# A change to a kernel

A Trainium2 kernel in Tile for eight cores. Each change is traced through the code before it is run; then its result is given, and at the end why.

## The inputs

From the reference program:

~~~python
D_MODEL = 1024
BATCH = 1
SEQ = 2048
DEPTH = 1
DEC_BATCH = 1
DEC_SEQ = 2048
PAST_LEN = 128
HEAD_DIM = 64
A_HEADS = 8
A_KV_HEADS = 2
A_GROUP = A_HEADS // A_KV_HEADS
B_HEADS = 8
A_WIDTH = A_HEADS * HEAD_DIM
A_KV_WIDTH = A_KV_HEADS * HEAD_DIM
B_WIDTH = B_HEADS * HEAD_DIM
MIX_WIDTH = A_WIDTH + B_WIDTH
WINDOW = 128
A_BLOCK = 128
ROT_DIM = HEAD_DIM // 4
ROPE_THETA = 500000.0
GRID_W = 64
NA_ROWS_MAX = 8
NA_COLS = 16
NA_COL_BLOCK = 16
NA_KEY_COLS = 32
NA_N_COL_BLOCKS = GRID_W // NA_COL_BLOCK
PLE_DIM = 256
EPS = 1e-6
IN_WIDTHS = (A_WIDTH, A_KV_WIDTH, A_KV_WIDTH, A_WIDTH, B_WIDTH, B_WIDTH, B_WIDTH, B_WIDTH)
IN_WIDTH = sum(IN_WIDTHS)
IN_SPLITS = [int(v) for v in np.cumsum(IN_WIDTHS)[:-1]]
kernel_name = 'hymba_style_window_gqa_neighbourhood_encoder'
_drawn_inputs = setup_float32
def setup_float32(seed: int = 0) -> dict:
    key = jax.random.key(0)
    ks = jax.random.split(key, 16)
    f32 = jnp.float32
    nrm = jax.random.normal
    return {
        'x_prompt': nrm(ks[0], (BATCH, SEQ, D_MODEL), f32),
        'x_sample': nrm(ks[1], (DEC_BATCH, DEC_SEQ, D_MODEL), f32),
        'p_prompt': nrm(ks[2], (DEPTH, BATCH, SEQ, PLE_DIM), f32),
        'p_sample': nrm(ks[3], (DEPTH, DEC_BATCH, DEC_SEQ, PLE_DIM), f32),
        'norm_w': 1.0 + 0.02 * nrm(ks[4], (DEPTH, D_MODEL), f32),
        'w_in': nrm(ks[5], (DEPTH, D_MODEL, IN_WIDTH), f32) * D_MODEL ** -0.5,
        'q_norm_a': 1.0 + 0.02 * nrm(ks[6], (DEPTH, HEAD_DIM), f32),
        'k_norm_a': 1.0 + 0.02 * nrm(ks[7], (DEPTH, HEAD_DIM), f32),
        'sink_a': 0.5 * nrm(ks[8], (DEPTH, A_HEADS), f32),
        'q_norm_b': 1.0 + 0.02 * nrm(ks[9], (DEPTH, HEAD_DIM), f32),
        'k_norm_b': 1.0 + 0.02 * nrm(ks[10], (DEPTH, HEAD_DIM), f32),
        'rpb_b': 0.1 * nrm(ks[11], (DEPTH, B_HEADS, 2 * NA_ROWS_MAX - 1, 2 * NA_COLS - 1), f32),
        'w_out': nrm(ks[12], (DEPTH, MIX_WIDTH, D_MODEL), f32) * MIX_WIDTH ** -0.5,
        'w_ple': nrm(ks[13], (DEPTH, PLE_DIM, D_MODEL), f32) * PLE_DIM ** -0.5,
        'w_ple_gate': nrm(ks[14], (DEPTH, D_MODEL, D_MODEL), f32) * D_MODEL ** -0.5,
    }
def setup_float32(seed=0):
    import zlib
    import numpy as np
    out = dict(_drawn_inputs(seed))
    spreads = {}
    factors = {'norm_w': 8.0,
     'q_norm_a': 8.0,
     'k_norm_a': 8.0,
     'sink_a': 8.0,
     'q_norm_b': 8.0,
     'k_norm_b': 8.0,
     'rpb_b': 8.0,
     'p_prompt': 3.543,
     'p_sample': 3.551,
     'w_ple': 3.537,
     'w_ple_gate': 5.069}
    for name, (base, spread) in spreads.items():
        noise = np.random.default_rng([zlib.crc32(name.encode()), seed]).standard_normal(out[name].shape)
        drawn = base * np.exp(spread * noise) if base else spread * noise
        out[name] = jnp.asarray(drawn.astype(out[name].dtype))
    for name, factor in factors.items():
        out[name] = (out[name] * factor).astype(out[name].dtype)
    return out
def setup_inputs():
    return {k: jnp.asarray(v).astype(jnp.bfloat16) for k, v in setup_float32(0).items()}
~~~

## The kernel

This version passes the check below.

~~~python
import numpy as np
import ml_dtypes
from contextlib import ExitStack
import concourse.bass as bass
import concourse.tile as tile
from concourse import mybir
from concourse.libnrt import (
    PhysicalAddress,
    get_dma_mask_from_physical,
    logical_to_physical_core_id,
)
BF = mybir.dt.bfloat16
F32 = mybir.dt.float32
HF = mybir.dt.float16
ACT = mybir.ActivationFunctionType
ALU = mybir.AluOpType
AX = mybir.AxisListType
NEG = -1e30
EPS = 1e-6
COLS = (384, 512, 512, 384)
VAR = (0, 1, 1, 2)
ROWS = (4, 8, 0, 12)
PIECES = ((0, 0, 1024), (1, 0, 512), (1, 512, 1024), (2, 0, 512), (2, 512, 1024)) + tuple((3, a, a + 256) for a in range(0, 1024, 256))
def input_shard_spec():
    return {}
def _tables():
    bf = ml_dtypes.bfloat16
    ident = np.eye(128, dtype=np.float32).astype(bf)
    inv = np.power(500000.0, -np.arange(0, 16, 2, dtype=np.float64) / 16.0)
    rope = np.zeros((8, 128, 4, 2, 16), np.float32)
    amask = np.full((8, 128, 3, 384), NEG, np.float32)
    bm = [np.full((8, 128, w), NEG, np.float32) for w in (384, 512, 384)]
    p = np.arange(128)
    for core in range(8):
        c = core % 4
        for j in range(4):
            pos = 512 * c + j * 128 + p
            ang = pos[:, None] * inv[None, :]
            rope[core, :, j, 0, :8] = np.cos(ang)
            rope[core, :, j, 0, 8:] = np.cos(ang)
            rope[core, :, j, 1, :8] = -np.sin(ang)
            rope[core, :, j, 1, 8:] = np.sin(ang)
        for v, j in enumerate((0, 1, 3)):
            q = 512 * c + 128 * j + p[:, None]
            k = 512 * c + 128 * (j - 1) + np.arange(384)[None, :]
            ok = (np.abs(k - q) <= 128) & (k >= 0) & (k < 2048)
            amask[core, :, v][ok] = 0.0
        rr, cc = p // 16, p % 16
        row = 8 * c + rr
        rs = np.clip(row - 4, 0, 24)[:, None]
        for v, n in enumerate((0, 1, 3)):
            ri, ci = [], []
            for s in (n, n + 1):
                c0, w = (0, 8) if s == 0 else ((56, 8) if s == 4 else (16 * s - 8, 16))
                for d in range(4):
                    ri.append(np.repeat(ROWS[d] + np.arange(4), w))
                    ci.append(np.tile(c0 + np.arange(w), 4))
            kr = (8 * c - 4 + np.concatenate(ri))[None, :]
            kc = np.concatenate(ci)[None, :]
            cs = np.clip(16 * n + cc - 8, 0, 48)[:, None]
            ok = (kr >= rs) & (kr < rs + 8) & (kc >= cs) & (kc < cs + 16)
            bm[v][core][ok] = 0.0
    bmask = np.concatenate(bm, axis=2)
    return (
        ident,
        rope.reshape(8 * 128, -1),
        amask.reshape(8 * 128, -1).astype(bf),
        bmask.reshape(8 * 128, -1).astype(bf),
    )
def kernel(tc, ins, outs):
    nc = tc.nc
    V, S, G, T, Y = nc.vector, nc.scalar, nc.gpsimd, nc.tensor, nc.sync
    pid = nc.partition_id()
    ident_np, rope_np, amask_np, bmask_np = _tables()
    ident_d = nc.inline_tensor(ident_np, name="c_ident")
    identh_d = nc.inline_tensor(ident_np.astype(np.float16), name="c_identh")
    rope_d = nc.inline_tensor(rope_np, name="c_rope")
    amask_d = nc.inline_tensor(amask_np, name="c_amask")
    bmask_d = nc.inline_tensor(bmask_np, name="c_bmask")
    xs = (ins["x_prompt"][0], ins["x_sample"][0])
    ps = (ins["p_prompt"][0, 0], ins["p_sample"][0, 0])
    w_in = ins["w_in"][0]
    stags = [nc.dram_tensor(f"stag{p}", [8, 128, b - a], BF)[:, :, :] for p, (_, a, b) in enumerate(PIECES)]
    rp = nc.dram_tensor("rp", [1, 136 + 3720 + 136], BF)[:, :]
    ud = nc.dram_tensor("ud", [16, 128, 32], BF)[:, :, :]
    with ExitStack() as es:
        pool = lambda name, bufs: es.enter_context(tc.sbuf_pool(name=name, bufs=bufs))
        psum = lambda name, bufs: es.enter_context(tc.psum_pool(name=name, bufs=bufs))
        cst = pool("cst", 1)
        big = pool("big", 1)
        xp = pool("xp", 2)
        sm = pool("sm", 4)
        wk = pool("wk", 2)
        fp = pool("fp", 4)
        sp = pool("sp", 4)
        pp = pool("pp", 4)
        pp2 = pool("pp2", 2)
        spp = psum("spp", 2)
        mmp = psum("mmp", 3)
        ptp = psum("ptp", 2)
        opp = psum("opp", 1)
        cidx = pid % 4
        def by_seq(emit):
            with tc.If(pid < 4) as cmp:
                emit(0)
            with cmp.Else():
                emit(1)
        def hand(name, dims):
            return bass.AP(tensor=ins[name], offset=0, ap=dims)
        warm = sm.tile([128, 1], F32, name="ss")
        V.memset(warm[:], 0.0)
        S.activation(out=warm[:], in_=warm[:], func=ACT.Sqrt)
        xn = big.tile([128, 4, 1024], BF, name="xg")
        def load_x(s):
            for j0, j1 in ((0, 1), (1, 2), (2, 3), (3, 4)):
                Y.dma_start(
                    out=xn[:, j0:j1, :],
                    in_=xs[s][bass.ds(cidx * 512 + 128 * j0, 128 * (j1 - j0)), :].rearrange("(j p) d -> p j d", p=128),
                )
        by_seq(load_x)
        nwb = xp.tile([128, 1024], BF, name="x2T")
        S.dma_start(out=nwb[:], in_=hand("norm_w", [[0, 128], [1, 1024]]))
        identh = cst.tile([128, 128], HF, name="identh")
        G.dma_start(out=identh[:], in_=identh_d[:, :])
        def wload(name, c0, n, eng, tag=None):
            tl = big.tile([128, 8, n], BF, name=tag or name)
            src = w_in.rearrange("(k p) n -> p k n", p=128)
            for h in range(2):
                eng.dma_start(out=tl[:, 4 * h : 4 * h + 4, :], in_=src[:, 4 * h : 4 * h + 4, c0 : c0 + n])
            return tl
        w_kva = wload("w_kva", 512, 256, Y)
        rope_t = cst.tile([128, 4, 2, 16], F32, name="rope_t")
        Y.dma_start(out=rope_t[:].rearrange("p a b c -> p (a b c)"), in_=rope_d[bass.ds(pid * 128, 128), :])
        def bcast(name, n):
            tl = cst.tile([128, n], BF, name=name + "_b")
            G.dma_start(out=tl[:], in_=hand(name, [[0, 128], [1, n]]))
            return tl
        qnw = bcast("q_norm_a", 64)
        knw = bcast("k_norm_a", 64)
        sinkb = bcast("sink_a", 8)
        aw = cst.tile([128, 2], BF, name="aw")
        bw = cst.tile([128, 2], BF, name="bw")
        V.memset(aw[:], 1.0)
        def wcols(tl, names, d0):
            for i, nm in enumerate(names):
                for h in range(2):
                    Y.dma_start(out=tl[64 * h + d0 : 64 * h + 64, i : i + 1], in_=bass.AP(tensor=ins[nm], offset=d0, ap=[[1, 64 - d0], [1, 1]]))
        rpt = cst.tile([128, 136], BF, name="rpt")
        V.memset(rpt[:], 0.0)
        Y.dma_start(out=rp[:, 0:136], in_=rpt[0:1, :])
        Y.dma_start(out=rp[:, 3856:3992], in_=rpt[0:1, :])
        Y.dma_start(out=rp[:, 136:3856], in_=hand("rpb_b", [[0, 1], [1, 3720]]))
        w_qa = wload("w_qa", 0, 512, Y)
        wcols(aw, ("q_norm_a", "k_norm_a"), 16)
        amask = cst.tile([128, 3, 384], BF, name="amask")
        Y.dma_start(out=amask[:].rearrange("p a b -> p (a b)"), in_=amask_d[bass.ds(pid * 128, 128), :])
        w_ga = wload("w_ga", 768, 512, Y)
        ident = cst.tile([128, 128], BF, name="ident")
        Y.dma_start(out=ident[:], in_=ident_d[:, :])
        Y.dma_start(
            out=ud.rearrange("c g u -> g c u"),
            in_=bass.AP(tensor=rp.tensor, offset=136 - 4 * 31 + 7, ap=[[31, 128], [-1, 16], [1, 32]]),
        )
        w_kvb = wload("w_kvb", 1792, 1024, Y, "w1024")
        R = big.tile([128, 8, 512], BF, name="ro")
        for rr in range(8):
            Y.dma_start(out=R[16 * rr : 16 * rr + 16, :, :], in_=bass.AP(tensor=ud.tensor, offset=32 * (7 - rr), ap=[[4096, 16], [480, 8], [1, 512]]))
        bmask = big.tile([128, 1280], BF, name="bmp")
        Y.dma_start(out=bmask[:], in_=bmask_d[bass.ds(pid * 128, 128), :])
        wcols(bw, ("q_norm_b", "k_norm_b"), 0)
        w_qgb = big.tile([128, 8, 1024], BF, name="w1024b")
        wsrc = w_in.rearrange("(k p) n -> p k n", p=128)
        Y.dma_start(out=w_qgb[:, :, 0:512], in_=wsrc[:, :, 1280:1792])
        Y.dma_start(out=w_qgb[:, :, 512:1024], in_=wsrc[:, :, 2816:3328])
        wl = {}
        wl["w_ple"] = big.tile([128, 2, 1024], BF, name="w_ple")
        Y.dma_start(out=wl["w_ple"][:], in_=ins["w_ple"][0].rearrange("(k p) n -> p k n", p=128))
        wqk = cst.tile([128, 1], F32, name="wqk")
        wqka = cst.tile([128, 1], F32, name="wqka")
        sink = cst.tile([128, 8], F32, name="sink")
        nsink = cst.tile([128, 8], F32, name="nsink")
        cw = cst.tile([128, 4, 2, 16], F32, name="cw")
        sw = cst.tile([128, 4, 2, 16], F32, name="sw")
        def fold(out, cols):
            V.tensor_tensor(out=out[:], in0=cols[:, 0:1], in1=cols[:, 1:2], op=ALU.mult)
            V.tensor_scalar(out=out[:], in0=out[:], scalar1=0.125, scalar2=None, op0=ALU.mult)
        def prep():
            V.tensor_copy(out=sink[:], in_=sinkb[:])
            for i, wn in ((1, knw), (0, qnw)):
                wv = wn[:, 0:16].unsqueeze(1).to_broadcast([128, 4, 16])
                G.tensor_tensor(out=cw[:, :, i, :], in0=rope_t[:, :, 0, :], in1=wv, op=ALU.mult)
                for b in range(2):
                    wv2 = wn[:, 8 - 8 * b : 16 - 8 * b].unsqueeze(1).to_broadcast([128, 4, 8])
                    G.tensor_tensor(out=sw[:, :, i, 8 * b : 8 * b + 8], in0=rope_t[:, :, 1, 8 * b : 8 * b + 8], in1=wv2, op=ALU.mult)
        Tb = [cst.tile([128, 8, w], BF, name=f"T{v}") for v, w in enumerate((384, 512, 384))]
        def load_tok(dst, src):
            def emit(s):
                for rr in range(8):
                    Y.dma_start(
                        out=dst[16 * rr : 16 * rr + 16, :, :],
                        in_=src[s][bass.ds(cidx * 512 + 64 * rr, 64), :].rearrange("(n c) d -> c n d", c=16),
                    )
            by_seq(emit)
        def build_tables():
            R4 = R[:].rearrange("p h (i u) -> p h i u", u=32)
            for v, mo in ((0, 0), (1, 384), (2, 896)):
                off = 0
                for half in range(2):
                    w = 8 if (v, half) in ((0, 0), (2, 1)) else 16
                    u0 = 8 if (v, half) == (0, 0) else 16 * half
                    for d in range(4):
                        sl = slice(off, off + 4 * w)
                        G.tensor_tensor(
                            out=Tb[v][:, :, sl].rearrange("p h (r u) -> p h r u", u=w),
                            in0=R4[:, :, ROWS[d] : ROWS[d] + 4, u0 : u0 + w],
                            in1=bmask[:, mo + off : mo + off + 4 * w].rearrange("p (r u) -> p r u", u=w).unsqueeze(1).to_broadcast([128, 8, 4, w]),
                            op=ALU.add,
                        )
                        off += 4 * w
                        yield
        hTq = big.tile([128, 8, 512], HF, name="hTq")
        hTk = big.tile([128, 8, 512], HF, name="hTk")
        hTn = big.tile([128, 8, 512], HF, name="hx")
        kT = big.tile([128, 4, 4, 256], HF, name="kT")
        vo = big.tile([128, 3, 512], BF, name="vo")
        vh = big.tile([128, 3, 512], BF, name="vh")
        ve = big.tile([128, 2, 512], BF, name="ve")
        kva = big.tile([128, 6, 2, 128], HF, name="kva")
        qaT = big.tile([128, 4, 2, 512], HF, name="qaT")
        qbT = big.tile([128, 4, 2, 512], HF, name="qbT")
        def zero(eng, qz):
            eng.memset(qz[0:64, :, 1, :], 0.0)
            eng.memset(qz[64:128, :, 0, :], 0.0)
        nhalf = cst.tile([128, 8], F32, name="nhalf")
        V.memset(nhalf[:], -0.5)
        zt = cst.tile([128, 1], F32, name="zt")
        epst = cst.tile([128, 1], F32, name="epst")
        V.memset(epst[:], EPS)
        def rstd(out, ssq, width, early):
            if early:
                S.activation(out=out, in_=ssq, func=ACT.Sqrt, bias=epst[:])
                V.reciprocal(out=out, in_=out)
            else:
                V.tensor_scalar(out=out, in0=ssq, scalar1=EPS, scalar2=None, op0=ALU.add)
                G.tensor_tensor(out=out, in0=out, in1=nhalf[:, 0:width], op=ALU.pow)
        def norm_x(n):
            ss = sm.tile([128, 1], F32, name="ss")
            pj = xp.tile([128, 1024], BF, name="y")
            S.activation(out=pj[:], in_=xn[:, n, :], func=ACT.Square, scale=1.0 / 32.0, accum_out=ss[:])
            rs = sm.tile([128, 1], F32, name="rs")
            rstd(rs[:], ss[:], 1, True)
            yield
            h = xp.tile([128, 1024], HF, name="h")
            V.scalar_tensor_tensor(out=h[:], in0=xn[:, n, :], scalar=rs[:], in1=nwb[:], op0=ALU.mult, op1=ALU.mult)
            pt = ptp.tile([128, 8, 128], HF, name="pt")
            for k in range(8):
                T.transpose(pt[:, k, :], h[:, 128 * k : 128 * k + 128], identh[:])
            yield
            if n in (0, 3):
                V.tensor_copy(out=hTn[:, :, 128 * n : 128 * n + 128], in_=pt[:])
            else:
                S.copy(out=hTn[:, :, 128 * n : 128 * n + 128], in_=pt[:])
            yield
        def permute_k(n):
            for r in (2 * n, 2 * n + 1):
                src = hTn[:, :, 64 * r : 64 * r + 64]
                G.tensor_copy(out=hTk[:, :, 128:512].rearrange("p k (s r c) -> p k s r c", r=8, c=16)[:, :, :, r, :], in_=src[:, :, 8:56].rearrange("p k (s c) -> p k s c", c=16))
                G.tensor_copy(out=hTk[:, :, 0:128].rearrange("p k (e r c) -> p k e r c", e=2, c=8)[:, :, :, r, :], in_=src.rearrange("p k (e c) -> p k e c", c=8)[:, :, 0:8:7, :])
        def permute_q(n):
            for r in (2 * n, 2 * n + 1):
                src = hTn[:, :, 64 * r : 64 * r + 64]
                G.tensor_copy(out=hTq[:].rearrange("p k (n r c) -> p k n r c", n=4, c=16)[:, :, :, r, :], in_=src.rearrange("p k (n c) -> p k n c", c=16))
        def proj(hT, t, w, c0, n, wide=False):
            ps_ = spp.tile([128, 512], F32, name="s") if wide else mmp.tile([128, 512], F32, name="mm")
            for k in range(8):
                T.matmul(ps_[:, 0:n], hT[:, k, 128 * t : 128 * t + 128], w[:, k, c0 : c0 + n], start=(k == 0), stop=(k == 7))
            return ps_
        def sum_rstd(sq, nh, early):
            ss = sm.tile([128, 8], F32, name="hss")
            V.reduce_sum(out=ss[:, 0:nh], in_=sq[:, 0 : nh * 64].rearrange("p (h d) -> p h d", d=64), axis=AX.X)
            rs = sm.tile([128, 8], F32, name="hrs")
            rstd(rs[:, 0:nh], ss[:, 0:nh], nh, early)
            return rs
        def head_rstd(ps_, nh):
            sq = wk.tile([128, 512], BF, name="sq")
            S.activation(out=sq[:, 0 : nh * 64], in_=ps_[:, 0 : nh * 64], func=ACT.Square, scale=0.125)
            return sum_rstd(sq, nh, False)
        def apply_rstd(out, ps_, rs, nh):
            V.tensor_tensor(
                out=out.rearrange("p (h d) -> p h d", d=64),
                in0=ps_[:, 0 : nh * 64].rearrange("p (h d) -> p h d", d=64),
                in1=rs[:, 0:nh].unsqueeze(2).to_broadcast([128, nh, 64]),
                op=ALU.mult,
            )
        def b_v(s):
            vp = proj(hTk, s, w_kvb, 512, 512)
            if s:
                S.copy(out=vo[:, s - 1, :], in_=vp[:])
            else:
                S.copy(out=ve[0:64, 0, :], in_=vp[0:64, :])
                S.copy(out=ve[0:64, 1, :], in_=vp[64:128, :])
        def b_k(s):
            kp = proj(hTk, s, w_kvb, 0, 512)
            rs = head_rstd(kp, 8)
            kn = wk.tile([128, 512], HF, name="kn")
            apply_rstd(kn[:], kp, rs, 8)
            def tail():
                pt = ptp.tile([128, 8, 128], HF, name="pt")
                for i in range(4):
                    T.transpose(pt[:, i, :], kn[:, 128 * i : 128 * i + 128], identh[:])
                if s:
                    V.tensor_copy(out=kT[:, 0:2, :, 64 * s - 32 : 64 * s + 32], in_=pt[:, 0:4, :].rearrange("p i (d c) -> p d i c", d=2))
                else:
                    for e in range(2):
                        V.tensor_copy(
                            out=kT[:, 0:2, :, 224 * e : 224 * e + 32],
                            in_=pt[:, 0:4, 64 * e : 64 * e + 64].rearrange("p i (d c) -> p d i c", d=2),
                        )
            return tail
        def silu_gate(out, ps_):
            th = fp.tile([128, 512], F32, name="f")
            S.activation(out=th[:], in_=ps_[:], func=ACT.Tanh, scale=0.5, bias=zt[:])
            V.scalar_tensor_tensor(out=out, in0=th[:], scalar=1.0, in1=ps_[:], op0=ALU.add, op1=ALU.mult)
        def rope_apply(t4, cv, sv, shape):
            a, b = shape
            ta = sm.tile([128, 8, 16], F32, name="ta")
            tb = sm.tile([128, 8, 16], F32, name="tb")
            ta4 = ta[:, 0 : a * b, :].rearrange("p (a b) d -> p a b d", a=a)
            tb4 = tb[:, 0 : a * b, :].rearrange("p (a b) d -> p a b d", a=a)
            V.tensor_tensor(out=ta4, in0=t4[:, :, :, 0:16], in1=cv(0, 16), op=ALU.mult)
            for h in range(2):
                V.tensor_tensor(out=tb4[:, :, :, 8 * h : 8 * h + 8], in0=t4[:, :, :, 8 - 8 * h : 16 - 8 * h], in1=sv(8 * h, 8 * h + 8), op=ALU.mult)
            V.tensor_tensor(out=t4[:, :, :, 0:16], in0=ta4, in1=tb4, op=ALU.add)
        def a_kv(g):
            kvp = (spp if g else mmp).tile([128, 512], F32, name="s" if g else "mm")
            for t in range(2):
                for k in range(8):
                    T.matmul(kvp[:, 256 * t : 256 * t + 256], hTn[:, k, 128 * (2 * g + t) : 128 * (2 * g + t) + 128], w_kva[:, k, :], start=(k == 0), stop=(k == 7))
            kv2 = kvp[:].rearrange("p (t x) -> p t x", t=2)
            S.copy(out=kva[:, 2 * g + 1 : 2 * g + 3, 1, :], in_=kv2[:, :, 128:256])
            sq = wk.tile([128, 512], BF, name="sq")
            S.activation(out=sq[:, 0:256].rearrange("p (t x) -> p t x", t=2), in_=kv2[:, :, 0:128], func=ACT.Square, scale=0.125)
            yield
            rs = sum_rstd(sq, 4, True)
            yield
            kb = wk.tile([128, 256], HF, name="kb")
            kb4 = kb[:].rearrange("p (t h d) -> p t h d", t=2, h=2)
            V.tensor_tensor(
                out=kb4,
                in0=kv2[:, :, 0:128].rearrange("p t (h d) -> p t h d", h=2),
                in1=rs[:, 0:4].rearrange("p (t h) -> p t h", t=2).unsqueeze(3).to_broadcast([128, 2, 2, 64]),
                op=ALU.mult,
            )
            rope_apply(
                kb4,
                lambda x, y: cw[:, 2 * g : 2 * g + 2, 1, x:y].unsqueeze(2).to_broadcast([128, 2, 2, y - x]),
                lambda x, y: sw[:, 2 * g : 2 * g + 2, 1, x:y].unsqueeze(2).to_broadcast([128, 2, 2, y - x]),
                (2, 2),
            )
            yield
            pt = ptp.tile([128, 8, 128], HF, name="pt")
            for t in range(2):
                T.transpose(pt[:, t, :], kb[:, 128 * t : 128 * t + 128], identh[:])
            S.copy(out=kva[:, 2 * g + 1 : 2 * g + 3, 0, :], in_=pt[:, 0:2, :])
            yield
        def a_q(j):
            early = j in (1, 2)
            qp = proj(hTn, j, w_qa, 0, 512, j in (2, 3))
            sq = wk.tile([128, 512], BF, name="sq")
            S.activation(out=sq[:], in_=qp[:], func=ACT.Square, scale=0.125)
            yield
            rq = sum_rstd(sq, 8, early)
            yield
            qb_ = wk.tile([128, 512], HF, name="kn")
            V.tensor_tensor(
                out=qb_[:].rearrange("p (i a d) -> p a i d", a=2, d=64),
                in0=qp[:].rearrange("p (a i d) -> p a i d", a=2, d=64),
                in1=rq[:].rearrange("p (a i) -> p a i", a=2).unsqueeze(3).to_broadcast([128, 2, 4, 64]),
                op=ALU.mult,
            )
            rope_apply(
                qb_[:].rearrange("p (i a d) -> p i a d", a=2, d=64),
                lambda x, y: cw[:, j, 0, x:y].unsqueeze(1).unsqueeze(1).to_broadcast([128, 4, 2, y - x]),
                lambda x, y: sw[:, j, 0, x:y].unsqueeze(1).unsqueeze(1).to_broadcast([128, 4, 2, y - x]),
                (4, 2),
            )
            yield
            pt = ptp.tile([128, 8, 128], HF, name="pt")
            for i in range(4):
                T.transpose(pt[:, i, :], qb_[:, 128 * i : 128 * i + 128], identh[:])
            for a in range(2):
                sl = slice(64 * a, 64 * a + 64)
                S.activation(out=qaT[sl, :, a, 128 * j : 128 * j + 128], in_=pt[sl, 0:4, :], func=ACT.Copy, scale=wqka[sl])
            yield
        def a_g(j, gab):
            gp = proj(hTn, j, w_ga, 0, 512)
            silu_gate(gab[:, j, :], gp)
        def b_q(n):
            qp = proj(hTq, n, w_qgb, 0, 512)
            rq = head_rstd(qp, 8)
            qn = wk.tile([128, 512], HF, name="kn")
            apply_rstd(qn[:], qp, rq, 8)
            def tail():
                pt = ptp.tile([128, 8, 128], HF, name="pt")
                for i in range(4):
                    T.transpose(pt[:, i, :], qn[:, 128 * i : 128 * i + 128], identh[:])
                S.activation(out=qbT[0:64, :, 0, 128 * n : 128 * n + 128], in_=pt[0:64, 0:4, :], func=ACT.Copy, scale=wqk[0:64])
                V.tensor_scalar(out=qbT[64:128, :, 1, 128 * n : 128 * n + 128], in0=pt[64:128, 0:4, :], scalar1=wqk[64:128], scalar2=None, op0=ALU.mult)
            return tail
        def b_g(n, gab):
            gp = proj(hTq, n, w_qgb, 512, 512)
            silu_gate(gab[:, 4 + n, :], gp)
        class Tile_:
            pass
        def begin():
            t = Tile_()
            t.nm = sm.tile([128, 8], F32, name="nm")
            t.den = sm.tile([128, 8], F32, name="den")
            return t
        def stage_s(t, it):
            it.pb = []
            for h in it.heads:
                s_ps = spp.tile([128, 512], F32, name="s")
                it.qk(h, s_ps)
                kw = 128 * it.nch
                s_sb = sp.tile([128, 512], F32, name="s_sb")
                V.tensor_tensor_reduce(
                    out=s_sb[:, 0:kw], in0=s_ps[:, 0:kw], in1=it.tbl(h), scale=-1.0, scalar=it.init(h),
                    op0=ALU.add, op1=ALU.min, accum_out=t.nm[:, h : h + 1],
                )
                pb = pp.tile([128, 512], BF, name="pb")
                S.activation(out=pb[:, 0:kw], in_=s_sb[:, 0:kw], func=ACT.Exp, scale=-1.0, bias=t.nm[:, h : h + 1], accum_out=t.den[:, h : h + 1])
                it.pb.append(pb)
        def stage_t(t, it):
            pt = ptp.tile([128, 8, 128], BF, name="pt")
            for a in range(2):
                for i in range(it.nch):
                    T.transpose(pt[:, a * it.nch + i, :], it.pb[a][:, 128 * i : 128 * i + 128], ident[:])
            it.pts = pp2.tile([128, 8, 128], BF, name="pts")
            n2 = 2 * it.nch
            if it.idx:
                S.copy(out=it.pts[:, 0:n2, :], in_=pt[:, 0:n2, :])
            else:
                V.tensor_copy(out=it.pts[:, 0:n2, :], in_=pt[:, 0:n2, :])
            if it.idx == 3:
                attn_den(t)
        def stage_o(t, it):
            if it.idx == 0:
                t.o = opp.tile([128, 512], F32, name="o")
            for a, h in enumerate(it.heads):
                for i in range(it.nch):
                    T.matmul(t.o[:, h * 64 : h * 64 + 64], it.pts[:, a * it.nch + i, :], it.pv(h, i), start=(i == 0), stop=(i == it.nch - 1))
            if it.idx == 3:
                t.fin(t)
        def attn_den(t):
            if t.sinks:
                sd = sm.tile([128, 8], F32, name="sd")
                V.tensor_tensor(out=sd[:], in0=t.nm[:], in1=sink[:], op=ALU.add)
                S.activation(out=sd[:], in_=sd[:], func=ACT.Exp)
                V.tensor_tensor(out=t.den[:], in0=t.den[:], in1=sd[:], op=ALU.add)
            V.tensor_scalar(out=t.den[:], in0=t.den[:], scalar1=2.0, scalar2=None, op0=ALU.mult)
            t.rd = sm.tile([128, 8], F32, name="rd")
            V.reciprocal(out=t.rd[:], in_=t.den[:])
        def attn_fin(t, g, store):
            rd = t.rd
            on = wk.tile([128, 512], BF, name="sq")
            V.tensor_tensor(out=on[:].rearrange("p (h d) -> p h d", d=64), in0=t.o[:].rearrange("p (h d) -> p h d", d=64), in1=rd[:].unsqueeze(2).to_broadcast([128, 8, 64]), op=ALU.mult)
            ob = wk.tile([128, 512], BF, name="ob")
            V.tensor_tensor(out=ob[:], in0=on[:], in1=g, op=ALU.mult)
            pt = ptp.tile([128, 8, 128], BF, name="pt")
            for i in range(4):
                T.transpose(pt[:, i, :], ob[:, 128 * i : 128 * i + 128], ident[:])
            store(pt)
        def make_a(j, gab, oT):
            t = begin()
            t.sinks = True
            mv = 0 if j == 0 else (2 if j == 3 else 1)
            def qk(h, s_ps):
                T.matmul(s_ps[:, 0:384], qaT[:, h % 4, h // 4, 128 * j : 128 * j + 128], kva[:, j : j + 3, 0, :], start=True, stop=True)
            def fin(t):
                def store(pt):
                    for r in range(2):
                        dst = oT()[:, 0:4, :].rearrange("p i (n r c) -> p i n r c", n=4, r=8)[:, :, :, 2 * j + r, :]
                        src = pt[:, 0:4, 64 * r : 64 * r + 64].rearrange("p i (n c) -> p i n c", n=4)
                        S.copy(out=dst, in_=src)
                attn_fin(t, gab[:, j, :], store)
            t.fin = fin
            for i in range(4):
                it = Tile_()
                it.heads, it.qk, it.nch, it.idx = (i, i + 4), qk, 3, i
                it.tbl = lambda h: amask[:, mv, :]
                it.init = lambda h: nsink[:, h : h + 1]
                it.pv = lambda h, ch: kva[:, j + ch, 1, 64 * (h // 4) : 64 * (h // 4) + 64]
                yield t, it
        def make_b(n, gab, oT):
            t = begin()
            t.sinks = False
            v = VAR[n]
            def qk(h, s_ps):
                lhsT = qbT[:, h // 2, h % 2, 128 * n : 128 * n + 128]
                k4 = kT[:, :, h // 2, :]
                if n == 0:
                    segs = ((0, 128, k4[:, :, 0:32]), (128, 384, k4[:, :, 32:96]))
                elif n == 3:
                    segs = ((0, 256, k4[:, :, 160:224]), (256, 384, k4[:, :, 224:256]))
                else:
                    segs = ((0, 512, k4[:, :, 64 * n - 32 : 64 * n + 96].rearrange("p d (s c) -> p s d c", s=2)),)
                for a, b, rhs in segs:
                    T.matmul(s_ps[:, a:b], lhsT, rhs, start=True, stop=True)
            chunks = []
            for s in (n, n + 1):
                if s == 0:
                    chunks.append(ve[:, 0, :])
                elif s == 4:
                    chunks.append(ve[:, 1, :])
                else:
                    chunks += [vo[:, s - 1, :], vh[:, s - 1, :]]
            def fin(t):
                def store(pt):
                    S.copy(out=oT()[:, 4:8, 128 * n : 128 * n + 128], in_=pt[:, 0:4, :])
                attn_fin(t, gab[:, 4 + n, :], store)
            t.fin = fin
            for i in range(4):
                it = Tile_()
                it.heads, it.qk, it.nch, it.idx = (2 * i, 2 * i + 1), qk, len(chunks), i
                it.tbl = lambda h: Tb[v][:, h, :]
                it.init = lambda h: 3e38
                it.pv = lambda h, ch: chunks[ch][:, 64 * h : 64 * h + 64]
                yield t, it
        def final(n, oT):
            x2 = xp.tile([128, 1024], BF, name="h")
            x2T = xp.tile([128, 8, 128], BF, name="x2T")
            pt = None
            def out_mm(ps_, hf, k0, k1):
                for k in range(k0, k1):
                    T.matmul(ps_[:], oT[:, k, 128 * n : 128 * n + 128], wl["w_out"][:, k, 512 * hf : 512 * hf + 512], start=(k == 0), stop=(k == 7))
            def p_T():
                pt2 = ptp.tile([128, 8, 128], BF, name="pt")
                for k in range(2):
                    T.transpose(pt2[:, k, :], p_res[:, n, 128 * k : 128 * k + 128], ident[:])
                S.copy(out=pT[:], in_=pt2[:, 0:2, :])
            pT = wk.tile([128, 2, 128], BF, name="pT")
            if n == 3:
                p_T()
                halves = []
                for hf in range(2):
                    halves.append(mmp.tile([128, 512], F32, name="mm"))
                    out_mm(halves[hf], hf, 0, 4)
                yield
            for hf in range(2):
                sl = slice(512 * hf, 512 * hf + 512)
                if n == 3:
                    ps_ = halves[hf]
                    out_mm(ps_, hf, 4, 8)
                else:
                    ps_ = mmp.tile([128, 512], F32, name="mm")
                    out_mm(ps_, hf, 0, 8)
                V.tensor_tensor(out=x2[:, sl], in0=ps_[:], in1=xq[:, n, sl], op=ALU.add)
                if hf == 0 and n < 3:
                    p_T()
                    yield
            for hf in range(2):
                pt = ptp.tile([128, 8, 128], BF, name="pt")
                for k in range(4):
                    T.transpose(pt[:, k, :], x2[:, 512 * hf + 128 * k : 512 * hf + 128 * k + 128], ident[:])
                if hf:
                    V.tensor_copy(out=x2T[:, 4:8, :], in_=pt[:, 0:4, :])
                else:
                    S.copy(out=x2T[:, 0:4, :], in_=pt[:, 0:4, :])
            yield
            y = xp.tile([128, 1024], BF, name="y")
            wd = 256 if n == 3 else 512
            for c0 in range(0, 1024, wd):
                sl, w = slice(c0, c0 + wd), wd
                gp = mmp.tile([128, 512], F32, name="mm")
                for k in range(8):
                    T.matmul(gp[:, 0:w], x2T[:, k, :], wl["w_ple_gate"][:, k, sl], start=(k == 0), stop=(k == 7))
                th = fp.tile([128, 512], F32, name="f")
                S.activation(out=th[:, 0:w], in_=gp[:, 0:w], func=ACT.Tanh, scale=0.5)
                pl = mmp.tile([128, 512], F32, name="mm")
                for k in range(2):
                    T.matmul(pl[:, 0:w], pT[:, k, :], wl["w_ple"][:, k, sl], start=(k == 0), stop=(k == 1))
                u = fp.tile([128, 512], F32, name="f")
                V.scalar_tensor_tensor(out=u[:, 0:w], in0=th[:, 0:w], scalar=1.0, in1=pl[:, 0:w], op0=ALU.add, op1=ALU.mult)
                V.scalar_tensor_tensor(out=y[:, sl], in0=u[:, 0:w], scalar=0.5, in1=x2[:, sl], op0=ALU.mult, op1=ALU.add)
                for p, (pn, a, b) in enumerate(PIECES):
                    if pn == n and b == c0 + wd:
                        send_out(p, y)
                        store_out(p)
                yield
        def phys(arm, dst):
            return logical_to_physical_core_id((arm.logical % 128) - arm.logical % 8 + dst, arm.node_id_4 & 1, trn_type="TRN2")
        def fan_in(arm, dst, srcs):
            return sum(get_dma_mask_from_physical(phys(arm, q), phys(arm, dst)).bit_count() for q in srcs)
        def route(arm, dst):
            ph = phys(arm, dst)
            return dict(
                pid=PhysicalAddress.from_phys(ph).pnc,
                routing_id=arm.pa.rid,
                dma_engine_mask=get_dma_mask_from_physical(arm.pa.phys, ph),
            )
        def halo_send(cc, sem, moves):
            for arm in tc.SwitchCoreId([mybir.EngineType.Pool], n=256):
                r = arm.logical % 8
                q, c = r & 4, r & 3
                up, dn = route(arm, q + (c + 1) % 4), route(arm, q + (c + 3) % 4)
                for to_up, dst, src in moves:
                    cc.remote_dma(dst, src, remote_sem=sem, **(up if to_up else dn))
        def halo_wait(cc, sem, times, acquire):
            for arm in tc.SwitchCoreId([mybir.EngineType.Pool], n=256):
                r = arm.logical % 8
                q, c = r & 4, r & 3
                cc.wait_inc(sem, times * fan_in(arm, r, (q + (c + 1) % 4, q + (c + 3) % 4)), acquire=acquire)
        with tc.collective(replica_groups=[list(range(8))], shared_outs=[*stags, kT[:], vh[:], ve[:], kva[:]], sems=2 + len(PIECES)) as cc:
            def send_out(p, y):
                n, a, b = PIECES[p]
                for arm in tc.SwitchCoreId([mybir.EngineType.Pool], n=256):
                    r = arm.logical % 8
                    cc.remote_dma(stags[p][r], y[:, a:b], remote_sem=cc.sems[2 + p], **route(arm, 0))
            def store_out(p):
                n, a, b = PIECES[p]
                for arm in tc.SwitchCoreId([mybir.EngineType.Pool], n=256):
                    if arm.logical % 8 == 0:
                        cc.wait_inc(cc.sems[2 + p], fan_in(arm, 0, range(8)), acquire=[stags[p]])
                for s in range(2):
                    src = stags[p][4 * s : 4 * s + 4].rearrange("c (r w) d -> (c r) w d", w=16)
                    dst = outs[s][0].rearrange("(b w) d -> b w d", w=64)[:, 16 * n : 16 * n + 16, a:b]
                    Y.dma_start(out=dst, in_=src, cond=pid == 0)
            def send_e():
                halo_send(cc, cc.sems[0], (
                    (1, ve[64:96], ve[32:64]),
                    (0, ve[96:128], ve[0:32]),
                ))
            def send_b():
                halo_send(cc, cc.sems[0], (
                    (1, kT[:, 2], kT[:, 1]),
                    (0, kT[:, 3], kT[:, 0]),
                    (1, vh[0:64], vo[64:128]),
                    (0, vh[64:128], vo[0:64]),
                ))
            late = []
            def defer(tail, depth):
                late.append(tail)
                while len(late) > depth:
                    late.pop(0)()
            def send_a():
                halo_send(cc, cc.sems[1], (
                    (1, kva[:, 0], kva[:, 4]),
                    (0, kva[:, 5], kva[:, 1]),
                ))
            with tc.manual_schedule(engines={mybir.EngineType.DVE, mybir.EngineType.Pool, mybir.EngineType.Activation}):
                nx = [norm_x(j) for j in range(4)]
                kv = [a_kv(g) for g in range(2)]
                qs = [a_q(j) for j in range(4)]
                zero(V, qaT)
                for i in (0, 0, 1, 1, 2, 0, 2, 3, 3, 1, 2, 3):
                    next(nx[i])
                prep()
                for j in range(4):
                    permute_k(j)
                for g in (kv[0], kv[1], kv[0], kv[1], qs[1], kv[0], kv[1], kv[0], qs[2], kv[1]):
                    next(g)
                send_a()
                fold(wqka, aw)
                next(qs[1])
                next(qs[2])
                S.activation(out=nsink[:], in_=sinkb[:], func=ACT.Copy, scale=-1.0)
                S.activation(out=zt[:], in_=epst[:], func=ACT.Copy, scale=0.0)
                for g in (qs[1], qs[0], qs[1], qs[0], qs[2], qs[3], qs[2], qs[3], qs[0], qs[0], qs[3], qs[3]):
                    next(g)
                zero(G, qbT)
                for j in range(4):
                    permute_q(j)
                fold(wqk, bw)
            gab = big.tile([128, 8, 512], BF, name="xg")
            tables = build_tables()
            def late_loads():
                nonlocal xq, p_res
                p_res = big.tile([128, 4, 256], BF, name="bmp")
                load_tok(p_res, ps)
                xq = big.tile([128, 4, 1024], BF, name="hx")
                load_tok(xq, xs)
            def w_late(name, tag):
                wl[name] = big.tile([128, 8, 1024], BF, name=tag)
                Y.dma_start(out=wl[name][:], in_=ins[name][0].rearrange("(k p) n -> p k n", p=128))
            xq = None
            p_res = None
            oT = None
            def fillers():
                a_g(1, gab)
                yield
                a_g(2, gab)
                yield
                a_g(0, gab)
                yield
                b_v(0)
                send_e()
                yield
                defer(b_k(0), 1)
                yield
                for s in (1, 2, 3):
                    b_v(s)
                    yield
                    defer(b_k(s), 1)
                    if s == 3:
                        defer(send_b, 1)
                        w_late("w_out", "w1024")
                    yield
                a_g(3, gab)
                defer(lambda: None, 0)
                late_loads()
                yield
                for n in range(4):
                    tail = b_q(n)
                    yield
                    b_g(n, gab)
                    tail()
                    if n == 3:
                        w_late("w_ple_gate", "w1024b")
                    yield
            fl = fillers()
            def items():
                for j in (1, 2, 0, 3):
                    yield from make_a(j, gab, lambda: oT)
                for n in range(4):
                    yield from make_b(n, gab, lambda: oT)
            hist = []
            gens = {}
            step = 0
            src = None
            sched = {22: 0, 23: 0, 24: 0, 25: 0, 26: 1, 27: 1, 28: 1, 29: 1, 30: 2, 31: 2, 32: 2, 33: 2, 34: 3}
            def unit(n):
                if n not in gens:
                    gens[n] = final(n, oT)
                next(gens[n])
            while True:
                if src is None:
                    src = items()
                for x in range(2):
                    next(tables, None)
                if step == 0:
                    oT = big.tile([128, 8, 512], BF, name="w_qa")
                cur = next(src, None)
                if step == 8:
                    halo_wait(cc, cc.sems[1], 1, [kva[:, 0], kva[:, 5]])
                if step == 16:
                    halo_wait(cc, cc.sems[0], 3, [kT[:, 2:4], vh[:], ve[64:128]])
                if cur:
                    stage_s(*cur)
                next(fl, None)
                hist.append(cur)
                if step >= 1 and hist[step - 1]:
                    stage_t(*hist[step - 1])
                if step >= 2 and hist[step - 2]:
                    stage_o(*hist[step - 2])
                if step in sched:
                    unit(sched[step])
                step += 1
                if step == 36:
                    break
            for n in (3, 3, 3, 3, 3):
                unit(n)
~~~

## The check

Each version is built for the chip and then run in the instruction-level simulator with its race detector on. The run must end, and the outputs must be finite and agree with the reference within bounds. A version can fail by a data race, a semaphore race, a deadlock, NaN or inf, wrong values, a read of memory that it has not written, or a refusal by the build. The simulator fills memory that was never written with NaN and refuses most reads of bytes that still belong to an earlier tile. Tile gives a tile its slot at its first write; tiles of one tag take their slots in the order in which the code first writes them, while other ready work may be reordered; a deadlock over slots is found when the kernel is built.

## Change 1, to the kernel above

~~~diff
--- before.py
+++ after.py
@@ -733,30 +733,31 @@
                 if n not in gens:
                     gens[n] = final(n, oT)
                 next(gens[n])
-            while True:
-                if src is None:
-                    src = items()
-                for x in range(2):
-                    next(tables, None)
-                if step == 0:
-                    oT = big.tile([128, 8, 512], BF, name="w_qa")
-                cur = next(src, None)
-                if step == 8:
-                    halo_wait(cc, cc.sems[1], 1, [kva[:, 0], kva[:, 5]])
-                if step == 16:
-                    halo_wait(cc, cc.sems[0], 3, [kT[:, 2:4], vh[:], ve[64:128]])
-                if cur:
-                    stage_s(*cur)
-                next(fl, None)
-                hist.append(cur)
-                if step >= 1 and hist[step - 1]:
-                    stage_t(*hist[step - 1])
-                if step >= 2 and hist[step - 2]:
-                    stage_o(*hist[step - 2])
-                if step in sched:
-                    unit(sched[step])
-                step += 1
-                if step == 36:
-                    break
+            with tc.manual_schedule(engines={mybir.EngineType.Pool}):
+                while True:
+                    if src is None:
+                        src = items()
+                    if step == 0:
+                        oT = big.tile([128, 8, 512], BF, name="w_qa")
+                    cur = next(src, None)
+                    if step == 8:
+                        halo_wait(cc, cc.sems[1], 1, [kva[:, 0], kva[:, 5]])
+                    if step == 16:
+                        halo_wait(cc, cc.sems[0], 3, [kT[:, 2:4], vh[:], ve[64:128]])
+                    if cur:
+                        stage_s(*cur)
+                    next(fl, None)
+                    hist.append(cur)
+                    if step >= 1 and hist[step - 1]:
+                        stage_t(*hist[step - 1])
+                    if step >= 2 and hist[step - 2]:
+                        stage_o(*hist[step - 2])
+                    if step in sched:
+                        unit(sched[step])
+                    for x in range(2):
+                        next(tables, None)
+                    step += 1
+                    if step == 36:
+                        break
             for n in (3, 3, 3, 3, 3):
                 unit(n)
~~~

### Trace

1. The hunk, in order.
   - The `while True` loop goes inside `with tc.manual_schedule(engines={mybir.EngineType.Pool})`. It touches the order of every Pool instruction traced in steps 0 to 35: table adds, `G.tensor_tensor(... op=ALU.pow)`, sends on `cc.sems[0]` and piece sends, and `halo_wait` and `store_out` waits.
   - The two lines `for x in range(2): next(tables, None)` move from the head of a step to its end. They touch `Tb`, `R` (tag `ro`) and `bmask` (tag `bmp`).
   - `oT`, `halo_wait`, `stage_s`, `next(fl, None)`, `stage_t`, `stage_o` and `unit` keep their relative order. The trailing `for n in (3, 3, 3, 3, 3)` stays outside the block. No shape, pool, bank or semaphore number changes.

2. Fillers, by step. The yields give: 0 `a_g(1)`, 1 `a_g(2)`, 2 `a_g(0)`, 3 `b_v(0)` and `send_e`, 4 `b_k(0)`, 5 `b_v(1)`, 6 `b_k(1)`, 7 `b_v(2)`, 8 `b_k(2)`, 9 `b_v(3)`, 10 `b_k(3)` with `w_late("w_out", "w1024")`, 11 `a_g(3)`, `defer(lambda: None, 0)` and `late_loads()`, then 12 to 19 `b_q` and `b_g` in turn. At step 10, `defer(b_k(3), 1)` runs tail 2 and `defer(send_b, 1)` runs tail 3, leaving `send_b` in `late`. Step 11 pops it. So `send_b` is traced at step 11, ahead of `late_loads()`.

3. Does in-order Pool put a wait ahead of the sends it needs on another core? The first wait is at step 8 on `cc.sems[1]`; `send_a()` is in the prologue. The second is at step 16 on `cc.sems[0]` with `times` 3. For each direction `send_e` gives 1 and `send_b` gives 2, so the count of 3 agrees. They sit at steps 3 and 11, both before 16, and the step 8 wait ahead of `send_b` needs only `send_a`. There is no cycle among cores, and the counts are unchanged.

4. Pool neighbours of the waits. `b_k(2)` at step 8 has its pow behind `halo_wait(cc, cc.sems[1], ...)`, and `b_q(2)` at step 16 has its pow behind the second wait. Those delay DVE work but feed nothing that a neighbour's `send_a`, `send_e` or `send_b` must have first, except that `send_b` needs this core's own part of `kT`, `kT[:, 0:2]`, including tail 2, whose pow follows the step 8 wait. That wait is met by prologue sends, so the chain ends.

5. Piece sends. `unit(0)` reaches its last chunk at step 25, where `send_out(0, y)` and then `store_out(0)` are traced. Core 0 waits on Pool for eight senders, its own send first. No other core waits for a piece from core 0, and no halo send follows step 11. In order, this closes.

6. Are the tables complete before they are read? `build_tables` yields 3 × 2 × 4 = 24 times. At two per step, steps 0 to 11 cover them: v=0 in steps 0 to 3, v=1 in 4 to 7, v=2 in 8 to 11. The first `it.tbl` of a B item is at step 16 (`for j in (1, 2, 0, 3)` takes 16 items), and the first with v=2 (n=3) is at step 28. Every read of `Tb` follows its writes in code order, so no NaN arises there.

7. What do the moved adds read? Each reads `bmask[:, mo + off : mo + off + 4 * w]` and `R4`. The tile is `bmask = big.tile([128, 1280], BF, name="bmp")`, in a pool of `bufs` 1. A second tile has that tag: `p_res = big.tile([128, 4, 256], BF, name="bmp")` in `late_loads()`, first written by `load_tok(p_res, ps)`. `R` has tag `ro`, which nothing else uses, so `R` is safe.

8. The two orders at step 11. Before the change, the adds numbered 23 and 24 came first, then `next(fl, None)` with `late_loads()`. The last `bmask` read thus preceded the first `p_res` write with nothing to spare. After the change, `next(fl, None)` at step 11 traces the eight DMAs of each arm into `p_res`, and only then do adds 23 and 24 run: v=2, half=1, w=8, d=2 and 3, columns 896 + 256 + 64 = 1216 to 1280 of `bmask`. Two reads of `bmask` are now coded after the first write of the tile that succeeds it in a one-slot tag.

9. What becomes of that? Is it a silent overwrite? `p_res` takes its slot at its first write, and `bmask` gives the slot up only when all its accessors have finished, adds 23 and 24 among them. So an overwrite is not the outcome of the slot rule; `p_res` must wait for adds traced after it.

10. Can those adds go ahead of the waiting loads? They depend on `R`, `bmask` and `Tb[2]`, none of which comes from `p_res`. If the loads were plain SP instructions, the adds on Pool could be scheduled first and the wait would close. But the loads are under `by_seq`, that is `with tc.If(pid < 4)` and its `Else`, which is scheduled as one unit that outside instructions cannot enter. Once that unit is begun, its first DMA needs the slot, while the adds that release it lie outside and after it. With Pool now in code order as well, if the conditional takes a place in Pool's order then adds 23 and 24 cannot move ahead of it: `p_res` waits for the adds and the adds wait for the conditional.

11. Whether the conditional takes a place on Pool is not shown: its body issues only `Y.dma_start`, and the lines of `tc.If` are left out. If it concerned SP alone and the builder held the unit back until the slot was free, the adds would pass. So the cycle is likely rather than certain.

12. Some other successors in one-slot tags. `w_out` over `w_kvb`: the last read is `b_k(3)`'s `proj` at step 10, ahead of `w_late`. `w_ple_gate` over `w_qgb`: the last read is `b_g(3)` at step 19, just ahead. `xq` over `hTn`: the last read is `a_g(3)` at step 11, ahead. `oT` over `w_qa`: the reads are in the prologue. None of these moved; only `bmp` is inverted.

13. New operands: none. The Trainium skill's PSUM page says GpSimd cannot touch PSUM; the Pool adds and pows work on `Tb`, `R`, `bmask`, `nhalf` and the `sm` tiles, all SBUF. No space changes.

14. Weighing. Semaphore counts, cross-core order and `Tb` completeness close. The one inversion is `bmask` being read twice after `p_res` has asked for its only slot, inside a conditional that cannot be interleaved and with Pool held to code order. The expected failure is a slot deadlock found at build. A read of bytes owned by another tile is a weaker possibility, and a pass remains if the SP-only conditional can be held back.

Verdict before the run: it deadlocks (chance of passing: 24 in 100).

### Result

The version deadlocked.

~~~text
concourse.bass_interp.DeadlockException: Deadlock detected!
Tile w1024b_4119 (needed by I-4120, InstDMACopy from kernel.py::685) is waiting for a slot of tag 'w1024b' (without tag= or offset=, a tile's tag is its name) of pool 'big' (bufs=1); all of that tag's slots are held by w1024b_209.
Tile bmp_3410 (needed by I-3411, BassTileConditionalBlock from kernel.py::104) is waiting for a slot of tag 'bmp' (without tag= or offset=, a tile's tag is its name) of pool 'big' (bufs=1); all of that tag's slots are held by bmp_203.
Tile pb_3578 (needed by I-3579, InstActivation from kernel.py::432) is waiting for a slot of tag 'pb' (without tag= or offset=, a tile's tag is its name) of pool 'pp' (bufs=4); all of that tag's slots are held by pb_3469, pb_3475, pb_3521, pb_3527.
Tile mm_3993 (needed by I-3994, InstMatmult from kernel.py::276) is waiting for a slot of tag 'mm' (without tag= or offset=, a tile's tag is its name) of pool 'mmp' (bufs=3); all of that tag's slots are held by mm_3477, mm_3586, mm_3939.
If the tiles on a line above must be live at the same time, raise bufs= for their tag or give some of them another tag.
Core 0, ins I-3429, BassTileConditionalBlock from kernel.py::104 deadlocked waiting for instruction I-3411, BassTileConditionalBlock from kernel.py::104 to start in instruction I-3429
Core 0, ins I-3429, BassTileConditionalBlock from kernel.py::104 deadlocked waiting for instruction I-3419, InstDMACopy from kernel.py::199 to start in instruction I-3429
Core 0, ins I-3429, BassTileConditionalBlock from kernel.py::104 deadlocked waiting for instruction I-3427, InstDMACopy from kernel.py::199 to start in instruction I-3429
Core 0, ins I-3461, InstTensorTensor from kernel.py::213 deadlocked waiting for instruction I-3429, BassTileConditionalBlock from kernel.py::104 to start in instruction I-3461
[cut]
~~~

## Trying a fix

Steps 8 and 10 found it: `bmp_3410`, needed by conditional I-3411, waits for `bmp_203`. I-3461 at line 213, likely one of adds 23 and 24, waits for conditional I-3429, which waits for I-3411. The repair can trace `late_loads()` after those adds; step 12 keeps the change intact.

~~~diff
--- before.py
+++ after.py
@@ -709,6 +709,6 @@
                 a_g(3, gab)
                 defer(lambda: None, 0)
+                yield
                 late_loads()
-                yield
                 for n in range(4):
                     tail = b_q(n)
~~~

Adds 23 and 24 end step 11, so they now precede both conditionals, even with Pool in code order. The last reads of `hTn`, in `a_g(3)`, also stay ahead of `xq`. Both loaded tiles are first used at step 22, and no count or space total changes. The remaining risk is a hidden cycle between ordered Pool work and a later slot of `mm` or `pb`; the printed order shows none, so a pass is likely. Chance of passing: 87 in 100.

The patched version passed the check.

The pass confirms that tracing `late_loads()` after adds 23 and 24 cures the fault, in the check; the patched version was not run on a chip. Every line of the change is kept. The loads into `p_res` and `xq` are now traced at step 12 instead of step 11. Moving the `next(tables, None)` loop ahead of `next(fl, None)` would also put the adds first, but no run tested that.

## Why change 1 failed

The deciding rules are the one-slot tag, from `big` with bufs=1, and Pool kept in code order across the conditional, from the message. The slot is not released until the last add has read `bmask`, and that add may not pass the conditionals. In the first kernel the two `next(tables, None)` calls stood at the head of the step, so adds 23 and 24 preceded `late_loads()`.

On a chip. The build stops while the instructions are being ordered, so no program exists and nothing reaches a chip.

The trace in hindsight. Steps 8 to 10 decided it. The result settles step 11's doubt: the conditional does hold back the Pool add. Step 11 rested on the unprinted lines of `tc.If`.

Step 1 is false where it lists the `halo_wait` and `store_out` waits among the Pool instructions, step 4 where it says the step 8 pow is "behind `halo_wait(cc, cc.sems[1], ...)`" on Pool and the step 16 pow "behind the second wait", and step 5 where "Core 0 waits on Pool": `cc.wait_inc` by default executes nothing and holds no engine; later accesses to the acquired buffers wait. None of these changes the finding, and the patched version passed with those waits as they were.

To carry over. When work that reads a tile in a one-slot tag is moved within a step and its engine is put under `tc.manual_schedule`, count the trips to find whether its last read still precedes the first write of the tag's next tile, above all when that write lies in a `tc.If`.
